# A change to a kernel

A Trainium2 kernel in raw Bass. Each change is traced through the code before it is run; then its result is given, and at the end why.

## The inputs

From the reference program:

~~~python
D_MODEL = 1024
BATCH = 1
SEQ = 256
DEPTH = 2
GRID_W = 64
CTX_LEN = 256
CHUNK = 128
A_GROUPS = 4
A_W = D_MODEL // 2
A_GROUP_DIM = A_W // A_GROUPS
B_HEAD_DIM = 64
B_W = D_MODEL // 2
B_HEADS = B_W // B_HEAD_DIM
WIN_H = 8
WIN_W = 16
MIX_IN = 2 * A_W + 3 * B_W
MIX_OUT = A_W + B_W
CONV_K = 31
CONV_W = D_MODEL
FFN = 4 * D_MODEL
N_EVEN = (DEPTH + 1) // 2
N_ODD = DEPTH // 2
EPS = 1e-6
NEG = -1e30
DEPTH_2 = 1
HEAD_DIM = 64
MOBA_HEADS = 8
DSA_HEADS = 8
N_HEADS = MOBA_HEADS + DSA_HEADS
MIX_WIDTH = N_HEADS * HEAD_DIM
MOBA_WIDTH = MOBA_HEADS * HEAD_DIM
DSA_WIDTH = DSA_HEADS * HEAD_DIM
MOBA_BLOCK = 256
MOBA_TOPK = 3
IDX_HEADS = 4
IDX_DIM = 64
DSA_TOPK_MAX = 256
N_BUCKETS = 32
MAX_DISTANCE = 4096
PEER_HEADS = 8
PEER_NKEYS = 128
PEER_EXPERTS = PEER_NKEYS * PEER_NKEYS
PEER_DKEY = 256
PEER_TOPK = 16
Q_CHUNK = 128
T_CHUNK = 128
PROJ_WIDTH = 3 * MOBA_WIDTH + 3 * DSA_WIDTH + IDX_HEADS * IDX_DIM + IDX_DIM + IDX_HEADS
_drawn_inputs = setup_inputs
def setup_inputs(seed=0):
    out = dict(first_inputs(seed))
    for name, value in second_inputs(seed + 1).items():
        if name != "x":
            out[name + "_2"] = value
    return out
def setup_inputs(seed=0):
    import zlib
    import numpy as np
    out = dict(_drawn_inputs(seed))
    spreads = {}
    factors = {'ln_v_g': 5.24,
     'b_sp': 2.967,
     'rpb': 8.0,
     'b_pw1': 8.0,
     'b_dw': 6.36,
     'ln_c_g': 4.646,
     'ln_c_b': 8.0,
     'b_pw2': 7.309,
     'b_ada_2': 3.113,
     'norm_attn_2': 6.692,
     'norm_ffn_2': 6.301,
     'norm_final_2': 2.798}
    for name, (base, spread) in spreads.items():
        noise = np.random.default_rng([zlib.crc32(name.encode()), seed]).standard_normal(out[name].shape)
        drawn = base * np.exp(spread * noise) if base else spread * noise
        out[name] = __import__('jax').numpy.asarray(drawn.astype(out[name].dtype))
    for name, factor in factors.items():
        out[name] = (out[name] * factor).astype(out[name].dtype)
    return out
~~~

## The kernel

This version passes the check below. Parts that the changes do not touch are left out, as marked.

~~~python
from contextlib import ExitStack
import concourse.bass as bass
from concourse import mybir
F32 = mybir.dt.float32
F32R = mybir.dt.float32r
U32 = mybir.dt.uint32
ALU = mybir.AluOpType
ACT = mybir.ActivationFunctionType
AX = mybir.AxisListType
NEG = -1e30
GONE = -3e38
EPS = 1e-6
SLOTS, MSLOTS = 4, 2
SPLITS = 3
COLS = [("c", 8), ("cc", 8), ("c2", 8), ("bm0", 48), ("bm1", 48), ("bm2", 48), ("ng", 32), ("lng", 4),
        ("bpw1", 16), ("wdw", 248), ("bdw", 8), ("lcg", 8), ("lcb", 8), ("bpw2", 8), ("na", 8), ("nf", 8), ("fg", 8)]
class Engine:
    def __init__(self, name, eng, sem):
        self.name, self.eng, self.sem, self.n, self.seen = name, eng, sem, 0, {}
    def wait(self, *marks):
        for m in marks:
            if m is None:
                continue
            if isinstance(m, list):
                self.wait(*m)
                continue
            key, sem, v = m
            if self.seen.get(key, 0) < v:
                self.eng.wait_ge(sem, v)
                self.seen[key] = v
    def did(self, ins):
        self.n += 1
        ins.then_inc(self.sem, 1)
        return (self.name, self.sem, self.n)
class Place:
    def __init__(self, ap, name=None, sem=None):
        self.ap, self.name, self.sem, self.n, self.free, self.here, self.read, self.full = ap, name, sem, 0, [], None, [], None
class Rota:
    def __init__(self, places):
        self.places, self.at = places, -1
    def next(self):
        self.at = (self.at + 1) % len(self.places)
        return self.places[self.at]
def program(nc, A, out):
    ctx = ExitStack()
    with ctx:
        def sb(name, shape, dt=F32):
            return ctx.enter_context(nc.sbuf_tensor(name, shape, dt))
        def sem(name):
            return ctx.enter_context(nc.semaphore(name))
        PE = Engine("pe", nc.tensor, sem("s_pe"))
        V = Engine("v", nc.vector, sem("s_v"))
        S = Engine("s", nc.scalar, sem("s_s"))
        G = Engine("g", nc.gpsimd, sem("s_g"))
        SP = Engine("sp", nc.sync, None)
        te, ve, se, ge = nc.tensor, nc.vector, nc.scalar, nc.gpsimd
        xT = sb("xT", [128, 8, 256])
        cT = sb("cT", [128, 8, 256])
        sq = sb("sq", [128, 8, 256])
        HID = sb("HID", [128, 7168])
        bias = sb("bias", [128, 4096])
        acc = sb("acc", [128, 2, 1024])
        P2 = sb("P2", [128, 2, 512])
        PT2 = sb("PT2", [128, 2, 512])
        On = sb("On", [128, 512])
        ncol = sum(n for _, n in COLS)
        cols = sb("cols", [128, ncol])
        bsp = sb("bsp", [128, 512])
        wsp = sb("wsp", [128, 512])
        ident = sb("ident", [128, 128])
        onesn = sb("onesn", [128, 128])
        ones = sb("ones", [128, 128])
        sc3 = sb("sc3", [128, 4, 8])
        M = sb("M", [128, 4, 48])
        ab = sb("ab", [128, 6, 8])
        rr = sb("rr", [128, 2, 256])
        sums = sb("sums", [128, 64])
        g2row = sb("g2row", [128, 1024])
        identr = sb("identr", [128, 128], F32R)
        early = ctx.enter_context(ExitStack())
        def esb(name, shape, dt=F32):
            return early.enter_context(nc.sbuf_tensor(name, shape, dt))
        ring = sb("ring", [128, SLOTS + MSLOTS, 2048])
        hH, hL = esb("hH", [128, 8, 256], F32R), esb("hL", [128, 8, 256], F32R)
        XB = esb("XB", [128, 4096], F32R)
        XH = XB[:, 0:2048].rearrange("p (k t) -> p k t", k=8)
        XL = XB[:, 2048:4096].rearrange("p (k t) -> p k t", k=8)
        WB = esb("WB", [128, SPLITS, 2, 1024], F32R)
        def f(ap):
            return ap.bitcast(F32)
        col, at = {}, 0
        for name, n in COLS:
            col[name] = cols[:, at:at + n]
            at += n
        banks = [ctx.enter_context(nc.psum_tensor(f"ps{i}", [128, 512], F32)) for i in range(8)]
        B8 = [Place(b) for b in banks]
        psum6, psum4 = Rota(B8[:6]), Rota(B8[:4])
        use4 = [False]
        def bank():
            return (psum4 if use4[0] else psum6).next()
        OB = B8[6:]
        slots = [Place(ring[:, i, :], f"slot{i}", sem(f"s_slot{i}")) for i in range(SLOTS + MSLOTS)]
        slots, mslots = Rota(slots[:SLOTS]), Rota(slots[SLOTS:])
        n_once = [0]
        def once(dst, src, eng=SP, *marks):
            n_once[0] += 1
            s = sem(f"s_once{n_once[0]}")
            eng.wait(*marks)
            eng.eng.dma_start(dst, src).then_inc(s, 16)
            return (f"once{n_once[0]}", s, 16)
        def load(src, ring=slots):
            p = ring.next()
            SP.wait(*p.free)
            assert p.n == 0 or p.free
            p.n += 16
            nc.sync.dma_start(p.ap, src).then_inc(p.sem, 16)
            p.here = (p.name, p.sem, p.n)
            p.free = []
            return p
        m_cols = once(cols[:], A["cols"])
        m_x = once(xT[:], A["xT"], S)
        g0 = G.did(ge.memset(ident[:], 0.0))
        m_ones = G.did(ge.memset(ones[:], 1.0))
        m_onesn = G.did(ge.memset(onesn[:], 1.0 / 1024))
        G.wait(g0)
        m_id = G.did(ge.affine_select(out=ident[:], in_=ident[:], compare_op=ALU.not_equal, fill=1.0, base=0,
                                      pattern=[[-1, 128]], channel_multiplier=1))
        S.wait(m_cols)
        m_sc = []
        for i, nm in ((0, "c"), (1, "cc"), (2, "c2")):
            m_sc.append(S.did(se.activation(sc3[:, i, :], col[nm], ACT.Silu)))
        plan = [("w_in", 1, "toks"), ("w_in", 0, "rows"), ("w_in", 2, "rows"), ("w_in", 3, "rows"), ("w_in", 4, "toks"),
                ("w_out", 0, "rows"), ("w_out", 1, "rows")]
        for i in range(2):
            for s in range(9):
                plan += [(f"ff1_{i}", s, "rows")] if s < 8 else []
                plan += [(f"ff2_{i}", s - 1, "down")] if s else []
            if i == 0:
                plan += [("pw1", s, "rows") for s in range(4)] + [("pw2", s, "rows") for s in range(2)]
        plan += [("w_in2", 6, "rows"), ("w_in2", 0, "rows"), ("w_in2", 1, "rows"), ("w_in2", 2, "toks"),
                 ("w_in2", 3, "rows"), ("w_in2", 4, "rows"), ("w_in2", 5, "toks"), ("w_out2", 0, "rows"), ("w_out2", 1, "rows")]
        plan += [("wq", s, "rows") for s in range(4)]
        plan = [(name, i, kind, u) for name, i, kind in plan for u in range(4)]
        splits = Rota([Place(WB[:, i, :, :]) for i in range(SPLITS)])
        ready, slot, pool_helps = [], [None], [True]
        rate = [0, 0]
        def split_next():
            name, i, kind, u = plan.pop(0)
            if u % 2 == 0:
                slot[0] = load(A[name][2 * i + u // 2])
            w = slot[0]
            v = u % 2
            p = splits.next()
            if kind == "toks":
                src, shape = w.ap[:, 1024 * v:1024 * v + 1024], lambda x: x
            elif kind == "rows":
                src, shape = w.ap.rearrange("p (k c) -> p k c", k=8)[:, :, 128 * v:128 * v + 128], \
                    lambda x: x.rearrange("p (k c) -> p k c", k=8)
            else:
                src, shape = w.ap.rearrange("p (k c) -> p k c", k=4)[:, :, 256 * v:256 * v + 256], \
                    lambda x: x.rearrange("p (k c) -> p k c", k=4)
            hi, lo = p.ap[:, 0, :], p.ap[:, 1, :]
            S.wait(w.here, *p.free)
            t = S.did(se.activation(shape(hi), src, ACT.Copy))
            E = G if pool_helps[0] and (u == 3 or (u == 1 and (kind == "down" or name == "wq"))) else V
            E.wait(w.here, t, *p.free)
            t = E.did(E.eng.tensor_tensor(shape(lo), src, f(shape(hi)), ALU.subtract))
            w.read = [*w.read, t] if v else [t]
            if v:
                w.free = w.read
            ready.append((name, u, hi, lo, t, p))
        def take(name):
            while len(ready) < SPLITS and plan:
                split_next()
            got = ready.pop(0)
            assert got[0] == name
            rate[1] += rate[0]
            while rate[1] >= 1:
                rate[1] -= 1
                mods()
            PE.wait(got[4])
            return got[2], got[3], got[5]
        m_M = {}
        acc_free = [None, None]
        def mod_total(layer, cg, a, t):
            p = bank()
            PE.wait(t, m_ones, *p.free)
            for j in range(8):
                mm = te.matmul(p.ap[:, j:j + 1], acc[:, a, j * 128:j * 128 + 128], ones[:, 0:1], start=True, stop=True)
            t = PE.did(mm)
            acc_free[a] = t
            V.wait(t)
            t = V.did(ve.tensor_tensor(M[:, layer, 8 * cg:8 * cg + 8], p.ap[:, 0:8],
                                       col[f"bm{layer}"][:, 8 * cg:8 * cg + 8], ALU.add))
            p.free = [t]
            m_M[(layer, cg)] = t
            if layer == 2 and cg == 5:
                for half in range(2):
                    c = slice(half * 512, half * 512 + 512)
                    p = bank()
                    PE.wait(m_ones, *p.free)
                    t = PE.did(te.matmul(p.ap[:, :], ones[:], acc[:, a, c], start=True, stop=True))
                    V.wait(t, m_g2b)
                    t = V.did(ve.tensor_tensor(g2row[:, c], p.ap[:, :], g2row[:, c], ALU.add))
                    p.free = [t]
                    m_g2row.append(t)
        def mod_units():
            na, due = 0, None
            for layer, src, sci, cgs in ((0, "um0", 0, range(2, 6)), (1, "um1", 0, range(6)), (2, "um2", 2, range(6))):
                for ci, cg in enumerate(cgs):
                    a, na = na % 2, na + 1
                    for kt in range(8):
                        k4 = kt % 2
                        if k4 == 0:
                            w = load(A[src][ci * 4 + kt // 2], mslots)
                        V.wait(w.here, m_sc[sci])
                        wk = w.ap[:, k4 * 1024:k4 * 1024 + 1024]
                        if kt == 0:
                            V.wait(acc_free[a])
                            t = V.did(ve.tensor_scalar(acc[:, a, :], wk, sc3[:, sci, 0:1], None, ALU.mult))
                        else:
                            V.wait(t)
                            t = V.did(ve.scalar_tensor_tensor(out=acc[:, a, :], in0=wk, scalar=sc3[:, sci, kt:kt + 1],
                                                              in1=acc[:, a, :], op0=ALU.mult, op1=ALU.add))
                        if k4 == 1:
                            w.free = [t]
                        if kt == 2 and due:
                            mod_total(*due)
                            due = None
                        yield
                    due = (layer, cg, a, t)
            mod_total(*due)
            yield
        m_g2b = once(g2row[:], A["g2b"].partition_broadcast(128), S)
        m_g2row = []
        units = mod_units()
        def mods(n=1):
            for _ in range(n):
                next(units, None)
        nb = [0]
        def rstd(p, scale=1.0):
            i = nb[0] % 2
            nb[0] += 1
            r = rr[:, i, :]
            V.wait(p.full)
            t = V.did(ve.tensor_scalar(r, p.ap[:, 0:256], scale, EPS, ALU.mult, ALU.add))
            p.free = [t]
            S.wait(t)
            t = S.did(se.activation(r, r, ACT.Sqrt))
            V.wait(t)
            t = V.did(ve.reciprocal(r, r))
            return r, t
        sq_free = []
        def moments(src, marks):
            p = bank()
            S.wait(sq_free)
            for kt in range(8):
                S.wait(marks[kt])
                t = S.did(se.activation(sq[:, kt, :], src[:, kt, :], ACT.Square))
                PE.wait(t, m_onesn, *(p.free if kt == 0 else []))
                mm = te.matmul(p.ap[:, 0:256], onesn[:], sq[:, kt, :], start=(kt == 0), stop=(kt == 7))
            p.full = PE.did(mm)
            return p
        def norm(src, marks, a, m_a, b, m_b, hi, lo, stats=None):
            r, t = stats or rstd(moments(src, marks))
            V.wait(t, m_a, sq_free)
            out_marks, his = [], []
            for kt in range(10):
                if kt < 8:
                    t = V.did(ve.scalar_tensor_tensor(out=sq[:, kt, :], in0=src[:, kt, :], scalar=a[:, kt:kt + 1],
                                                      in1=r, op0=ALU.mult, op1=ALU.mult))
                    S.wait(t, m_b)
                    his.append(S.did(se.activation(hi[:, kt, :], sq[:, kt, :], ACT.Identity, bias=b[:, kt:kt + 1])))
                if kt >= 2:
                    k = kt - 2
                    V.wait(his[k])
                    out_marks.append(V.did(ve.scalar_tensor_tensor(out=lo[:, k, :], in0=sq[:, k, :], scalar=b[:, k:k + 1],
                                                                   in1=f(hi[:, k, :]), op0=ALU.add, op1=ALU.subtract)))
            sq_free[:] = [his[-1], out_marks[-1]]
            return out_marks
        def norm_plain(src, marks, a, dst):
            r, t = rstd(moments(src, marks))
            V.wait(t)
            return [V.did(ve.scalar_tensor_tensor(out=dst[:, kt, :], in0=src[:, kt, :], scalar=a[:, kt:kt + 1],
                                                  in1=r, op0=ALU.mult, op1=ALU.mult)) for kt in range(8)]
        na = [0]
        def affine(layer, half, g, mark):
            i = na[0] % 6
            na[0] += 1
            V.wait(mark)
            t = V.did(ve.scalar_tensor_tensor(out=ab[:, i, :], in0=M[:, layer, 24 * half + 8:24 * half + 16], scalar=1.0,
                                              in1=g, op0=ALU.add, op1=ALU.mult))
            return ab[:, i, :], t, M[:, layer, 24 * half:24 * half + 8]
        def rows_of(name, outs, tiles=4):
            for m in range(tiles):
                wh, wl, place = take(name)
                for hi, lo, marks, use in outs:
                    p = bank()
                    PE.wait(*p.free)
                    for kt in range(8):
                        PE.wait(marks[kt])
                        c = slice(kt * 128, kt * 128 + 128)
                        te.matmul(p.ap[:, 0:256], wh[:, c], hi[:, kt, :], start=(kt == 0), stop=False)
                        te.matmul(p.ap[:, 0:256], wh[:, c], lo[:, kt, :], start=False, stop=False)
                        mm = te.matmul(p.ap[:, 0:256], wl[:, c], hi[:, kt, :], start=False, stop=(kt == 7))
                    t = PE.did(mm)
                    place.free = [t]
                    p.free = [use(m, p.ap[:, 0:256], t)]
        def toks_of(name, outs):
            bk = [(o, j, bank()) for o in outs for j in range(2)]
            for u in range(4):
                wh, wl, place = take(name)
                for (hi, lo, marks, use), j, p in bk:
                    PE.wait(*(p.free if u == 0 else []))
                    for i in range(2):
                        kt = 2 * u + i
                        PE.wait(marks[kt])
                        c, r = slice(i * 512, i * 512 + 512), slice(j * 128, j * 128 + 128)
                        te.matmul(p.ap[:, :], hi[:, kt, r], wh[:, c], start=(kt == 0), stop=False)
                        te.matmul(p.ap[:, :], hi[:, kt, r], wl[:, c], start=False, stop=False)
                        mm = te.matmul(p.ap[:, :], lo[:, kt, r], wh[:, c], start=False, stop=(kt == 7))
                    t = PE.did(mm)
                    place.free = [t]
                    if u == 3:
                        p.free = [use(j, p.ap[:, :], t)]
        turn = [0]
        def copy(dst, src, t, scale=None):
            turn[0] += 1
            if turn[0] % 2:
                S.wait(t)
                return S.did(se.activation(dst, src, ACT.Copy))
            V.wait(t)
            return V.did(ve.tensor_copy(dst, src))
        x_sums = moments(xT, [m_x] * 8)
        sums_c, sums_x = HID[:, 0:2048], HID[:, 2048:4096]
        prod = [HID[:, 4096:6144], bias[:, 0:2048], bias[:, 2048:4096]]
        t_c = t_x = None
        t_p = [None] * 3
        for kt in range(8):
            if kt == 3:
                x_stats = rstd(x_sums)
            w = load(A["wm0"][kt], mslots if kt in (4, 5) else slots)
            V.wait(w.here, m_sc[0], t_c)
            S.wait(w.here, m_sc[1], t_p[kt % 3])
            if kt == 0:
                t_c = V.did(ve.tensor_scalar(sums_c, w.ap, sc3[:, 0, 0:1], None, ALU.mult))
                t = t_x = S.did(se.activation(sums_x, w.ap, ACT.Copy, scale=sc3[:, 1, 0:1]))
            else:
                t_c = V.did(ve.scalar_tensor_tensor(out=sums_c, in0=w.ap, scalar=sc3[:, 0, kt:kt + 1], in1=sums_c,
                                                    op0=ALU.mult, op1=ALU.add))
                t = S.did(se.activation(prod[kt % 3], w.ap, ACT.Copy, scale=sc3[:, 1, kt:kt + 1]))
                G.wait(t, t_x)
                t_x = t_p[kt % 3] = G.did(ge.tensor_tensor(sums_x, sums_x, prod[kt % 3], ALU.add))
            w.free = [t_c, t]
        def mod0(sums, t, row):
            p = bank()
            PE.wait(t, m_ones, *p.free)
            for j in range(16):
                mm = te.matmul(p.ap[:, j:j + 1], sums[:, j * 128:j * 128 + 128], ones[:, 0:1], start=True, stop=True)
            V.wait(PE.did(mm), m_cols)
            t = V.did(ve.tensor_tensor(M[:, row, 0:16], p.ap[:, 0:16], col["bm0"][:, 0:16], ALU.add))
            p.free = [t]
            return t
        while len(ready) < SPLITS:
            split_next()
        m_M0 = mod0(sums_c, t_c, 0)
        a, t_a, b = affine(0, 0, col["ng"][:, 0:8], [m_M0, m_cols])
        h_m = norm(xT, [m_x] * 8, a, t_a, b, m_M0, hH, hL, x_stats)
        m_c = once(cT[:], A["cxT"])
        m_wsp = once(wsp[:], A["wspT"])
        m_bsp = once(bsp[:], A["bsp"].partition_broadcast(128))
        uT = HID[:, 0:1024].rearrange("p (m t) -> p m t", m=4)
        qT = HID[:, 1024:2048].rearrange("p (m t) -> p m t", m=4)
        kT = HID[:, 2048:4096].rearrange("p (m t) -> p m t", m=4)
        vN = HID[:, 4096:6144].rearrange("p (j c) -> p j c", j=4)
        gsq = HID[:, 6144:6656]
        gm = HID[:, 6656:7168]
        gel = P2
        rate[0] = 0.9
        t_gel = [None, None]
        def use(j, ps, t):
            S.wait(t)
            t_gel[j] = S.did(se.activation(gel[:, j, :], ps, ACT.Gelu_apprx_tanh))
            return t_gel[j]
        toks_of("w_in", [(hH, hL, h_m, use)])
        t_u = []
        def use(m, ps, t):
            S.wait(t)
            t_u.append(S.did(se.activation(uT[:, m, :], ps, ACT.Gelu_apprx_tanh)))
            return t_u[-1]
        rows_of("w_in", [(hH, hL, h_m, use)])
        t_gn = []
        def gate_norm():
            for j in range(2):
                gv = gel[:, j, :].rearrange("p (g c) -> p g c", g=4)
                sv = gsq.rearrange("p (g c) -> p g c", g=4)
                mu, var = sums[:, 48:52], sums[:, 52:56]
                V.wait(t_gel[j])
                V.wait(V.did(ve.tensor_reduce(mu, gv, AX.X, ALU.add)))
                V.wait(V.did(ve.tensor_scalar(mu, mu, 1.0 / 128, None, ALU.mult)))
                V.wait(V.did(ve.tensor_tensor(gv, gv, mu.unsqueeze(2).broadcast_to([128, 4, 128]), ALU.subtract)))
                yield
                V.wait(V.did(ve.tensor_tensor(sv, gv, gv, ALU.mult)))
                V.wait(V.did(ve.tensor_reduce(var, sv, AX.X, ALU.add)))
                t = V.did(ve.tensor_scalar(var, var, 1.0 / 128, EPS, ALU.mult, ALU.add))
                yield
                S.wait(t)
                t = S.did(se.activation(var, var, ACT.Sqrt))
                yield
                V.wait(t)
                V.wait(V.did(ve.reciprocal(var, var)))
                t_gn.append(V.did(ve.tensor_tensor(gv, gv, var.unsqueeze(2).broadcast_to([128, 4, 128]), ALU.mult)))
                V.wait(t_gn[-1])
                yield
        gates = gate_norm()
        t_q = []
        def use(m, ps, t):
            t_q.append(copy(qT[:, m, :], ps, t))
            next(gates)
            return t_q[-1]
        rows_of("w_in", [(hH, hL, h_m, use)])
        m_bias = once(bias[:], A["bias1"], SP, t_x)
        m_Mc = mod0(sums_x, t_x, 3)
        V.wait(m_Mc)
        ca, t_ca = ab[:, 5, :], V.did(ve.scalar_tensor_tensor(out=ab[:, 5, :], in0=M[:, 3, 8:16], scalar=1.0,
                                                             in1=col["ng"][:, 0:8], op0=ALU.add, op1=ALU.mult))
        hc_m = norm(cT, [m_c] * 8, ca, t_ca, M[:, 3, 0:8], m_Mc, XH, XL)
        t_k = []
        def keep(dst, marks, c=slice(0, 256)):
            def use(m, ps, t):
                marks.append(copy(dst[:, m, c], ps, t))
                next(gates, None)
                return marks[-1]
            return use
        rows_of("w_in", [(hH, hL, h_m, keep(kT, t_k)), (XH, XL, hc_m, keep(kT, t_k, slice(256, 512)))])
        t_v = []
        def to_cat(base, n, src, t):
            c = slice(n * 128, n * 128 + 128)
            S.wait(t_v)
            s3 = src.rearrange("p (g c) -> p g c", g=4)
            S.wait(t)
            t = S.did(se.activation(XH[:, base:base + 4, c], s3, ACT.Copy))
            V.wait(t)
            t = V.did(ve.tensor_tensor(XL[:, base:base + 4, c], s3, f(XH[:, base:base + 4, c]), ALU.subtract))
            V.wait(t)
            return t
        for _ in gates:
            pass
        mixed, t_mixed = [gm, On], []
        for n in range(2):
            p = bank()
# ... lines 452 to 470 left out
        def attend(units, keys, q_of, k_of, v_of, score, base, marks, step=lambda: None):
# ... lines 472 to 474 left out
            def head(i):
# ... lines 476 to 489 left out
                S.wait(t)
                t = S.did(se.activation(Pb, Pb, ACT.Exp, bias=ng, accum_out=sums[:, 8 * n + h:8 * n + h + 1]))
                st[i] = {"t_p": t}
            def turned(i):
# ... lines 494 to 505 left out
                else:
                    t = S.did(se.activation(PT2[:, i % 2, 0:nk], p.ap[:, 0:nk], ACT.Copy))
                p.free = [t]
                st[i]["t_pt"] = t
            def summed(i):
                n, h = units[i]
                nj = keys(n) // 128
                o = B8[4 + 2 * n + h // 4]
                PE.wait(st[i]["t_pt"], *(o.free if h % 4 == 0 else []))
                for j in range(nj):
                    mm = te.matmul(o.ap[:, h % 4 * 128:h % 4 * 128 + 128], PT2[:, i % 2, j * 128:j * 128 + 128], v_of(h, j),
                                   start=(j == 0), stop=(j == nj - 1))
                t = PE.did(mm)
                st[i]["t_o"] = t
                return t if h == 7 else None
            def out(i, t):
                n = units[i][0]
                V.wait(t, st[i]["t_p"], done)
                t1 = V.did(ve.reciprocal(sums[:, 8 * n:8 * n + 8], sums[:, 8 * n:8 * n + 8]))
                V.wait(t1)
                for q in range(2):
# ... lines 527 to 529 left out
                    for b in range(2):
                        t1 = V.did(ve.tensor_tensor(o4[:, :, 64 * b:64 * b + 64], ov[:, :, 192 * b:192 * b + 64],
                                                    r4[:, :, b:b + 1].broadcast_to([128, 2, 64]), ALU.mult))
                    B8[4 + 2 * n + q].free = [t1]
                p = bank()
# ... lines 535 to 558 left out
        def score(n, h, ps, Pb):
            t2 = S.did(se.activation(Pb[:, 256:512], ps[:, 256:512], ACT.Copy, scale=0.125))
            V.wait(t2)
            t1 = V.did(ve.scalar_tensor_tensor(out=Pb[:, 0:256], in0=ps[:, 0:256], scalar=0.125, in1=bv[:, h, n, :],
                                               op0=ALU.mult, op1=ALU.add))
            return [t1, t2]
        r0 = lambda h: 64 * (h % 2)
        steps = [0]
        def aside():
            if steps[0] in (2, 4):
                n = steps[0] // 2 - 1
                t_cat.append(to_cat(0, n, mixed[n], t_mixed[n]))
            steps[0] += 1
            if steps[0] % 2:
                mods()
# ... lines 574 to 580 left out
        def residual(kt0, gate, m_g):
            def use(m, ps, t):
                kt = kt0 + m
                V.wait(t, m_g, x_m[kt])
                x_m[kt] = V.did(ve.scalar_tensor_tensor(out=xT[:, kt, :], in0=ps, scalar=gate[:, kt:kt + 1],
                                                        in1=xT[:, kt, :], op0=ALU.mult, op1=ALU.add))
                return x_m[kt]
            return use
# ... lines 589 to 593 left out
        def mlp(layer, g, w1, w2, mod_rate):
# ... lines 595 to 602 left out
            def tail():
                if tails:
                    s, m, hi, lo, r, t = tails.pop(0)
                    S.wait(t)
                    t = S.did(se.activation(hi[:, m, :], r, ACT.Copy))
                    V.wait(t)
                    t_h[(s, m)] = V.did(ve.tensor_tensor(lo[:, m, :], r, f(hi[:, m, :]), ALU.subtract))
# ... lines 610 to 636 left out
            for s in range(8):
                hi = XB[:, 2048 * (s % 2):2048 * (s % 2) + 1024].rearrange("p (m t) -> p m t", m=4)
                lo = XB[:, 2048 * (s % 2) + 1024:2048 * (s % 2) + 2048].rearrange("p (m t) -> p m t", m=4)
                def use(m, ps, t):
                    r = relu[:, s % 2, m, :]
                    S.wait(t, down_done.get(s - 2), t_h.get((s - 2, m)))
                    t_ps = S.did(se.activation(r, ps, ACT.Relu))
                    G.wait(t_ps)
                    t = G.did(ge.tensor_tensor(r, r, r, ALU.mult))
                    tail()
                    tails.append((s, m, hi, lo, r, t))
                    return t_ps
# ... lines 649 to 673 left out
        ON_V, ON_POOL, ON_PE = (1, 2, 3, 4), (0,), (5, 6, 7)
        def conv_v(kt):
            V.wait(g_m[kt])
            t = V.did(ve.tensor_scalar(yc[:, kt, :], yp[:, kt, 0:256], wdw[:, 0, kt:kt + 1], col["bdw"][:, kt:kt + 1],
                                       ALU.mult, ALU.add))
            yield True
            for k in range(1, 31):
                V.wait(t)
                t = V.did(ve.scalar_tensor_tensor(out=yc[:, kt, :], in0=yp[:, kt, k:k + 256], scalar=wdw[:, k, kt:kt + 1],
                                                  in1=yc[:, kt, :], op0=ALU.mult, op1=ALU.add))
                if k == 30:
                    y_m[kt] = t
                yield k < 30
        chains, begun = [], set()
        def pump(n):
            for _ in range(n):
                for kt in ON_V:
                    if len(chains) < 2 and kt not in begun and g_m[kt] is not None:
                        begun.add(kt)
                        chains.append(conv_v(kt))
                if not chains:
                    return
                c = chains.pop(0)
                if next(c):
                    chains.append(c)
        def conv_pool(kt):
            G.wait(g_m[kt])
            G.wait(G.did(ge.tensor_scalar(yc[:, kt, :], yp[:, kt, 0:256], wdw[:, 0, kt:kt + 1], col["bdw"][:, kt:kt + 1],
                                          ALU.mult, ALU.add)))
            for k in range(1, 31):
                G.wait(G.did(ge.tensor_scalar(ctmp, yp[:, kt, k:k + 256], wdw[:, k, kt:kt + 1], None, ALU.mult)))
                t = G.did(ge.tensor_tensor(yc[:, kt, :], yc[:, kt, :], ctmp, ALU.add))
                G.wait(t)
            y_m[kt] = t
        taken = [0]
        def use(m, ps, t):
# ... lines 710 to 712 left out
            if i % 2 == 0:
                S.wait(t, g_m[kt - 4] if kt >= 4 else None)
                g_m[kt] = None
                sig[kt] = S.did(se.activation(sg[:, kt % 4, :], ps, ACT.Sigmoid, bias=col["bpw1"][:, 8 + kt:9 + kt]))
                pump(4)
                return sig[kt]
# ... lines 719 to 732 left out
        for kt in ON_PE:
            p = bank()
            PE.wait(g_m[kt], *p.free)
            for k in range(31):
                d, nd = nd % 8, nd + 1
                S.wait(dfree[d], m_id)
                t = S.did(se.activation(dg[:, d, :], ident[:], ACT.Copy, scale=wdw[:, k, kt:kt + 1]))
                PE.wait(t)
                dfree[d] = PE.did(te.matmul(p.ap[:, 0:256], dg[:, d, :], yp[:, kt, k:k + 256], start=(k == 0), stop=(k == 30)))
            S.wait(dfree[d])
            y_m[kt] = S.did(se.activation(yc[:, kt, :], p.ap[:, 0:256], ACT.Identity, bias=col["bdw"][:, kt:kt + 1]))
            p.free = [y_m[kt]]
            pump(31)
# ... lines 746 to 761 left out
        for kt in range(8):
            S.wait(y_m[kt])
            t = S.did(se.activation(yc[:, kt, :], yc[:, kt, :], ACT.Silu, bias=col["lcb"][:, kt:kt + 1]))
            S.wait(t)
            t = S.did(se.activation(XH[:, kt, :], yc[:, kt, :], ACT.Copy))
            V.wait(t)
            y_m[kt] = V.did(ve.tensor_tensor(XL[:, kt, :], yc[:, kt, :], f(XH[:, kt, :]), ALU.subtract))
        tmp = HID[:, 0:2048].rearrange("p (k t) -> p k t", k=8)
        rate[0] = 1
        for b in range(2):
            def use(m, ps, t):
                kt = 4 * b + m
                S.wait(t, t_gb)
                t = S.did(se.activation(tmp[:, kt, :], ps, ACT.Identity, bias=ab[:, 4, kt:kt + 1], scale=M[:, 1, 16 + kt:17 + kt]))
                V.wait(t, x_m[kt])
                x_m[kt] = V.did(ve.tensor_tensor(xT[:, kt, :], xT[:, kt, :], tmp[:, kt, :], ALU.add))
                return t
# ... lines 779 to 801 left out
        def use(m, ps, t):
# ... lines 803 to 805 left out
            S.wait(t)
            t1 = S.did(se.activation(sq[:, 0, :], ps, ACT.Square))
            t2 = S.did(se.activation(ik, ps, ACT.Copy))
            t_iq.append(t2)
            q = bank()
# ... lines 811 to 832 left out
        def pick(n):
# ... lines 834 to 847 left out
            G.wait(("v", V.sem, V.n))
            t = G.did(ge.affine_select(out=sco[:, 0:nk], in_=sco[:, 0:nk], compare_op=ALU.is_ge, fill=NEG, base=n * 128,
                                       pattern=[[-1, nk]], channel_multiplier=1))
            V.wait(t)
# ... lines 852 to 869 left out
        def score(n, h, ps, Pb):
            nk = 128 * (n + 1)
            return [V.did(ve.scalar_tensor_tensor(out=Pb, in0=ps[:, 0:nk], scalar=0.125, in1=b2[:, h, 256 - nk:256],
                                                  op0=ALU.mult, op1=ALU.add))]
# ... lines 874 to 876 left out
        def pick_on():
            next(picks, None)
            next(picks, None)
# ... lines 880 to 885 left out
        def score(n, h, ps, Pb):
            nk = 128 * (n + 1)
            V.wait(V.did(ve.scalar_tensor_tensor(out=Pb, in0=ps[:, 0:nk], scalar=0.125, in1=b2[:, 8 + h, 256 - nk:256],
                                                 op0=ALU.mult, op1=ALU.add)))
            return [V.did(ve.tensor_tensor(Pb, Pb, pen[:, n, 0:nk], ALU.add))]
# ... lines 891 to 931 left out
        for eng in (V, S, G):
            eng.wait(*spent)
        t_io = G.did(ge.iota(io16, pattern=[[1, 16]], base=0, channel_multiplier=0, allow_small_or_imprecise_dtypes=True))
        diag_free = [None] * 8
        dn = [0]
        t_eu, t_g, t_sc = {}, {}, {}
        def scores(n, h):
            p = bank()
            PE.wait(t_pq, m_sub, *p.free)
            for k in range(2):
                j = 2 * h + k
                mm = te.matmul(p.ap[:, k * 128:k * 128 + 128], pq[:, j, n * 128:n * 128 + 128], subk[:, j, :],
                               start=True, stop=True)
            S.wait(PE.did(mm))
            t = S.did(se.activation(sS[n][:, 2 * h:2 * h + 2, :], p.ap[:, 0:256].rearrange("p (k n) -> p k n", k=2), ACT.Copy))
            p.free = [t]
            t_sc[(n, h)] = t
        def best16(vals, idx, src, work):
            V.wait(V.did(ve.max(vals[:, 0:8], src)))
            V.did(ve.max_index(idx[:, 0:8], vals[:, 0:8], src))
            V.wait(V.did(ve.match_replace(work, vals[:, 0:8], src, GONE)))
            V.wait(V.did(ve.max(vals[:, 8:16], work)))
            t = V.did(ve.max_index(idx[:, 8:16], vals[:, 8:16], work))
            V.wait(t)
            return t
        def route(n, h):
# ... lines 958 to 962 left out
            c3 = cand.rearrange("p (a b) -> p a b", a=16)
            V.wait(V.did(ve.tensor_tensor(c3, st[:, 2 * h, :].unsqueeze(2).broadcast_to([128, 16, 16]),
                                          st[:, 2 * h + 1, :].unsqueeze(1).broadcast_to([128, 16, 16]), ALU.add)))
            V.wait(t_g.get("last"))
            yield
# ... lines 968 to 972 left out
            for s in range(2):
                yield
                if s == 0:
                    S.wait(t_ng)
                    t_g["last"] = S.did(se.activation(ge_[:, h, :], gs, ACT.Exp, bias=ng[:, h:h + 1],
                                                      accum_out=zs[:, h:h + 1]))
                V.wait(V.did(ve.tensor_tensor(eq, io16.unsqueeze(1).broadcast_to([128, 16, 16]),
                                              pf[:, s, :].unsqueeze(2).broadcast_to([128, 16, 16]), ALU.is_equal)))
                V.wait(V.did(ve.tensor_tensor(eq, eq, ixf[:, 2 * h + s, :].unsqueeze(1).broadcast_to([128, 16, 16]), ALU.mult)))
                V.wait(V.did(ve.tensor_reduce(ef[:, s, :], eq, AX.X, ALU.add)))
            V.wait(V.did(ve.scalar_tensor_tensor(out=e1, in0=ef[:, 0, :], scalar=128.0, in1=ef[:, 1, :],
# ... lines 984 to 986 left out
            V.wait(t_g["last"])
            V.wait(V.did(ve.reciprocal(zs[:, h:h + 1], zs[:, h:h + 1])))
            t_g[(n, h)] = V.did(ve.tensor_scalar(ge_[:, h, :], ge_[:, h, :], zs[:, h:h + 1], None, ALU.mult))
            V.wait(t_g[(n, h)])
        routes = (None for n in range(2) for h in range(8) for _ in route(n, h))
        def routed(n, h):
            while (n, h) not in t_eu:
                next(routes, None)
        t_gath = {}
        LOT = 2
        def gather(n, h, k0):
            got = []
            G.wait(t_eu[(n, h)])
            for k in range(k0, k0 + LOT):
                r = rows.next()
                G.wait(*r.free)
                r.n += 16
                nc.gpsimd.indirect_dma_start(r.ap, None, A["uv"], bass.IndirectOffsetOnAxis(ap=eu[:, h, k:k + 1], axis=0))\
                    .then_inc(r.sem, 16)
                r.here = (r.name, r.sem, r.n)
                got.append(r)
            return got
        def dot(n, h, k0, got):
            V.wait(t_nat)
            for i, r in enumerate(got):
                V.wait(r.here)
                t = V.did(ve.tensor_tensor_reduce(r.ap[:, 0:1024], r.ap[:, 0:1024], hN[:, n, :], 1.0, 0.0, ALU.mult, ALU.add,
                                                  dots[:, h, k0 + i:k0 + i + 1]))
            t_gath[h] = t
            S.wait(t)
            t = S.did(se.activation(dots[:, h, k0:k0 + LOT], dots[:, h, k0:k0 + LOT], ACT.Gelu))
            return t
        def mix(n, h, k0, got, t):
# ... lines 1020 to 1038 left out
        def finish(n, t):
# ... lines 1040 to 1048 left out
            S.wait(t)
            t = S.did(se.activation(ms, ms, ACT.Sqrt))
            V.wait(t)
            V.wait(V.did(ve.reciprocal(ms, ms)))
            t = V.did(ve.scalar_tensor_tensor(out=xN[:, n, :], in0=xN[:, n, :], scalar=ms, in1=nfrow, op0=ALU.mult, op1=ALU.mult))
            return once(out[0, n * 128:n * 128 + 128, :], xN[:, n, :], SP, t)
        rows = Rota([])
        def add_rows(aps_free):
            at = rows.at + 1
            for ap, free in aps_free:
                assert free
                i = len(rows.places)
                rows.places.insert(at, Place(ap, f"row{i}", sem(f"s_row{i}")))
                rows.places[at].free = free
                at += 1
        lots = [(n, h, k0) for n in range(2) for h in range(8) for k0 in range(0, 16, LOT)]
        queue = []
        def ask():
            n, h, k0 = lots.pop(0)
            routed(n, h)
            queue.append((n, h, k0, gather(n, h, k0)))
        def dotted():
            g = queue.pop(0)
            pending.append((*g, dot(*g)))
        def behind():
            n, h, k0, got, t = pending.pop(0)
            t = mix(n, h, k0, got, t)
            if h == 7 and k0 == 16 - LOT:
                fin.append(finish(n, t))
        def more_rows():
            got = [slots.places[(at[0] + i) % len(slots.places)] for i in range(LOT)]
            at[0] += LOT
            add_rows([(p.ap, p.free) for p in got])
            ask()
# ... lines 1083 to 1085 left out
        G.wait(m_id)
        m_idr = G.did(ge.tensor_copy(identr[:], ident[:]))
        for s in range(4):
            def use(m, ps, t):
# ... lines 1090 to 1129 left out
        early.close()
        xN = sb("xN", [128, 2, 1024])
        add_rows([(sb(f"row{i}", [128, 2048])[:], spent) for i in range(6)])
        for eng in (V, S):
            eng.wait(*spent)
# ... lines 1135 to 1155 left out
def kernel(**inputs):
# ... lines 1157 to 1160 left out
    def column(v):
        return v.reshape(-1, 128).T
    def streamed(w):
        n = w.shape[1] // 512
        return np.ascontiguousarray(w.reshape(4, 2, 128, n, 512).transpose(3, 0, 2, 1, 4).reshape(4 * n, 128, 1024)
                                    .reshape(n, 2, 2, 128, 1024).transpose(0, 1, 3, 2, 4).reshape(2 * n, 128, 2048))
    def tiled(w, c=256):
        k, n = w.shape
        return np.ascontiguousarray(w.reshape(k // 128, 128, n // c, c).transpose(2, 1, 0, 3).reshape(n // c, 128, k // 128 * c))
    def units(w):
        return np.ascontiguousarray(w.reshape(4, 2, 128, 6, 1024).transpose(3, 0, 2, 1, 4).reshape(24, 128, 2048))
    def channels(v):
        return np.ascontiguousarray(v[0].T.reshape(8, 128, 256).transpose(1, 0, 2))
# ... lines 1174 to 1187 left out
    def blocks(w, kinds):
        return np.concatenate([(tiled if k == "r" else streamed)(w[:, 512 * i:512 * i + 512]) for i, k in enumerate(kinds)])
# ... lines 1190 to 1221 left out
    aps = {k: nc.dram_tensor(f"in_{k}", v.shape, mybir.dt.from_np(v.dtype), kind="ExternalInput").ap() for k, v in arr.items()}
    out = nc.dram_tensor("out_0", (1, 256, 1024), F32, kind="ExternalOutput").ap()
# ... lines 1224 to 1227 left out
~~~

## The check

Each version is built for the chip and then run in the instruction-level simulator with its race detector on. The run must end, and the outputs must be finite and agree with the reference within bounds. A version can fail by a data race, a semaphore race, a deadlock, NaN or inf, wrong values, a read of memory that it has not written, or a refusal by the build. The simulator fills memory that was never written with NaN and refuses most reads of bytes that still belong to an earlier tile. The race detector takes semaphore waits and drains, with what follows from them, as order. Queue order serves between TensorE's matmuls and transposes, except in the row-tile case below; on another engine it does not order a compute instruction's write after an earlier compute instruction's read, whatever the distance. It also counts as data races, when nothing orders them, two engines on one PSUM bank and 32-partition quadrant, reads included; two matmuls from different row tiles of one tiling mode into one bank and quadrant; and two Pool instructions in which different Q7 cores both read or both write the same 16 partitions, the cores being counted from each operand's start partition. A wait on an engine's compute instruction covers its earlier compute instructions. Most reads of SBUF or PSUM bytes last written under another tensor's name are refused, padding included.

## Change 1, to the kernel above

~~~diff
--- before.py
+++ after.py
@@ -75,6 +75,7 @@
         ab = sb("ab", [128, 6, 8])
         rr = sb("rr", [128, 2, 256])
         sums = sb("sums", [128, 64])
+        half = sb("half", [128, 1])
         g2row = sb("g2row", [128, 1024])
         identr = sb("identr", [128, 128], F32R)
         early = ctx.enter_context(ExitStack())
@@ -120,6 +121,7 @@
         m_cols = once(cols[:], A["cols"])
         m_x = once(xT[:], A["xT"], S)
         g0 = G.did(ge.memset(ident[:], 0.0))
+        m_half = G.did(ge.memset(half[:], -0.5))
         m_ones = G.did(ge.memset(ones[:], 1.0))
         m_onesn = G.did(ge.memset(onesn[:], 1.0 / 1024))
         G.wait(g0)
@@ -245,10 +247,8 @@
             V.wait(p.full)
             t = V.did(ve.tensor_scalar(r, p.ap[:, 0:256], scale, EPS, ALU.mult, ALU.add))
             p.free = [t]
-            S.wait(t)
-            t = S.did(se.activation(r, r, ACT.Sqrt))
-            V.wait(t)
-            t = V.did(ve.reciprocal(r, r))
+            G.wait(t, m_half)
+            t = G.did(ge.tensor_tensor(r, r, half[:, 0:1].broadcast_to([128, 256]), ALU.pow))
             return r, t
         sq_free = []
         def moments(src, marks):
~~~

### Trace

1. The diff, hunk by hunk.
   - Hunk 1: new SBUF tensor `half`, [128, 1] F32, allocated between `sums` and `g2row`.
   - Hunk 2: a Pool memset of -0.5 into `half`, the second Pool instruction, mark `m_half`. It moves `m_ones`, `m_onesn` and `m_id` from 2, 3, 4 to 3, 4, 5 on `s_g`.
   - Hunk 3: in `rstd`, the ScalarE `Sqrt` and VectorE `reciprocal` on `rr[:, i, :]` become one Pool `tensor_tensor` with `ALU.pow`. `S.wait(t)` and `V.wait(t)` go, and the returned mark is now Pool's.

2. Space. Printed `sb`/`esb` allocations per partition: 202 KiB of large and half-KiB items (206848 bytes), plus `cols` 524*4 = 2096, `sc3` 128, `M` 768, `ab` 192, `sums` 256. The total is 210288 before and 210292 after, or 32 bytes more if padded. Against about 208 KiB, about 2,500 bytes remain. The late phase frees `hH`, `hL`, `XB` and `WB` (57344) and adds `xN` plus six rows (57344), so the total stays the same. 4 or 32 bytes still fit. Left-out allocations could alter this; none is guessed.

3. Does the shifted count break a wait? `did` returns the live `self.n`, so every mark follows. `G.wait(g0)` waits for 1 as before. The affine_select's read of `ident` stays guarded.

4. Who writes `half` before it is read? Only the memset, over all 128 partitions and the one column. `G.wait(t, m_half)` puts a wait for `s_g` >= 2 before the first pow. Later calls skip it through `seen`. `broadcast_to([128, 256])` reads only element 0, so no padding is touched.

5. Is the name `half` rebound? In `mod_total`, `for half in range(2)` is local; in `affine` it is a parameter. `rstd` therefore sees the tensor as far as printed program lines go; left-out program lines cannot be checked.

6. Operand legality. The pow reads `r` and `half`, both SBUF F32, and writes `r`. PSUM is still read by VectorE in `p.ap[:, 0:256]`, so Pool meets no PSUM. All operands start at partition 0, so each core stays on its own 16 partitions. Whether Pool's `tensor_tensor` takes pow, the Trainium skill does not say; this is the remaining builder risk.

7. Values: `r` is mean square * scale + EPS. For non-negative input, pow with -0.5 is 1/sqrt, the same quantity. A negative base would already have made `Sqrt` give NaN.

8. First call, `x_stats` at kt = 3, i = 0: VectorE writes `rr[:, 0, :]`, Pool waits on that mark, and writes it in place. `norm` runs `V.wait(t, m_a, sq_free)` before reading `in1=r`; `norm_plain` runs `V.wait(t)`. Third call, i = 0 again: VectorE rewrites a buffer whose last pow it already awaited. Its own older reads came before the second call's tensor_scalar, and VectorE waited on a Pool mark that waited on that tensor_scalar. That closes the reuse.

9. What did the removed `S.wait(t)` cover? It put ScalarE after `p.full`, hence after PE's reads of `sq`. After `norm`, ScalarE writes `hi` only past `S.wait(t, m_b)`, on a VectorE mark that follows PE. After `norm_plain`, `sq_free` is not updated, so can a later Square overwrite `sq` under PE? In the printed `use`, `S.wait(t)` is on a later PE matmul, covering earlier PE reads. A later `moments` waits `marks[kt]` of newer data; its callers are partly left out, and no printed path lacks the order.

10. What did the removed `V.wait` on Sqrt cover? ScalarE up to that point. `p.full` already follows the last Square, so in the printed callers only work between `moments` and `rstd` differs: kt 0 to 2 writing `sums_x` and `prod`. Their consumers use `G.wait(t, t_x)`, and `m_bias` waits `t_x`; PE waits `t_x` in `mod0`. No VectorE reader of those bytes leaned on Sqrt.

11. Deadlock: every mark awaited by the pow was issued earlier in program text, and all queues follow that text, so no cycle forms. Pool's delay only costs time.

12. Weighing. No certain fault appears. The riskiest new access is Pool's in-place write of `rr`, closed by `G.wait(t, m_half)` before it and `V.wait(t, m_a, sq_free)` after it. Residual risks are the builder's view of pow and unseen callers of `rstd`. The forecast is a pass.

Verdict before the run: it passes the check (chance of passing: 77 in 100).

### Result

The version passed the check.

## Why change 1 passed

A near version was refused by the build:

~~~text
AssertionError: tensor_tensor on nc.gpsimd: divide with in0 dt.float32, in1 dt.float32 and out dt.float32 has no Pool-engine datapath: with a floating-point out the Pool engine runs only pow, or add, subtract and mult on floating-point inputs (neuron-cc: NCC_IBIR766 "the Pool engine only supports pow/add/subtract/mult for float TensorTensor", or NCC_IXCG966 / NCC_IXCG083 when in0 is a 32- or 64-bit integer); use nc.vector.tensor_tensor
  line 1224, in kernel: program(nc, aps, out)
  line 341, in program: x_stats = rstd(x_sums)
  line 251, in rstd: t = G.did(ge.tensor_tensor(r, ones[:, 0:1].broadcast_to([128, 256]), r, ALU.divide))
~~~

From that version to this one:

~~~diff
--- before.py
+++ after.py
@@ -76,4 +76,5 @@
         rr = sb("rr", [128, 2, 256])
         sums = sb("sums", [128, 64])
+        half = sb("half", [128, 1])
         g2row = sb("g2row", [128, 1024])
         identr = sb("identr", [128, 128], F32R)
@@ -121,4 +122,5 @@
         m_x = once(xT[:], A["xT"], S)
         g0 = G.did(ge.memset(ident[:], 0.0))
+        m_half = G.did(ge.memset(half[:], -0.5))
         m_ones = G.did(ge.memset(ones[:], 1.0))
         m_onesn = G.did(ge.memset(onesn[:], 1.0 / 1024))
@@ -246,8 +248,6 @@
             t = V.did(ve.tensor_scalar(r, p.ap[:, 0:256], scale, EPS, ALU.mult, ALU.add))
             p.free = [t]
-            S.wait(t)
-            t = S.did(se.activation(r, r, ACT.Sqrt))
-            G.wait(t)
-            t = G.did(ge.tensor_tensor(r, ones[:, 0:1].broadcast_to([128, 256]), r, ALU.divide))
+            G.wait(t, m_half)
+            t = G.did(ge.tensor_tensor(r, r, half[:, 0:1].broadcast_to([128, 256]), ALU.pow))
             return r, t
         sq_free = []
~~~

The riskiest place was the new Pool instruction `ge.tensor_tensor(r, r, half[:, 0:1].broadcast_to([128, 256]), ALU.pow)`: the build must accept the operation on that engine. The near version differed there by `ALU.divide`, with a ScalarE `Sqrt` before it, and was refused. Its message gives the deciding rule: with a floating-point output the Pool engine runs only pow, or add, subtract and mult on floating-point inputs. Pow with F32 operands is on that list, and an exponent of -0.5 gives the reciprocal square root in one operation, so no divide is needed.

The code settles the ordering. VectorE alone reads the PSUM bank; `G.wait(t, m_half)` holds the pow behind its `tensor_scalar`, and `V.wait(t, m_a, sq_free)` in `norm`, or `V.wait(t)` in `norm_plain`, holds the readers behind the pow. The memset of `half` is ordered before the first pow too, though by an earlier Pool wait: at kt = 2, `G.wait(t, t_x)` waits for `s_g` at 6, which covers the memset at 2. The accuracy of Pool's pow on a chip is not run.

The trace in hindsight. The decisive step was 6, which kept Pool off PSUM but left pow's legality open; the build's acceptance settles that doubt.

Step 4 is false: "puts a wait for `s_g` >= 2 before the first pow". At kt = 1 the Pool add is number 6, and at kt = 2 `G.wait(t, t_x)` emits a wait for 6, so `seen` is already 6 and `m_half` emits nothing at kt = 3. The memset is covered all the same.

The byte total in step 2 recounts to 210288, and the build shows that the space fits. Steps 5, 8 and 9 rested partly on left-out callers; the pass found no fault there.

To carry over. When float elementwise work moves to Pool's `tensor_tensor`, check the ALU operation against the few that the build allows there (pow, add, subtract, mult), then the marks that the new producer hands to its readers. When crediting a wait, check whether the `seen` table already skips it.
